# A change to a kernel

A Trainium2 kernel in raw Bass. Each change is traced through the code before it is run; then its result is given, and at the end why.

## The inputs

From the reference program:

~~~python
D_MODEL = 1024
BATCH = 1
SEQ = 1024
DEPTH = 1
CHUNK = 64
PLE_DIM = 256
NORM_EPS = 1e-6
NEG_INF = -1e30
GLA_HEADS = 4
GLA_DK = 128
GLA_DV = 256
GLA_GATE_RANK = 16
GLA_GATE_TEMP = 16.0
SWA_Q_HEADS = 16
SWA_KV_HEADS = 4
SWA_GROUP = SWA_Q_HEADS // SWA_KV_HEADS
SWA_HEAD_DIM = 64
SWA_WINDOW = 128
SWA_WINDOW_CHUNKS = SWA_WINDOW // CHUNK
PEER_HEADS = 8
PEER_NKEYS = 128
PEER_EXPERTS = PEER_NKEYS * PEER_NKEYS
PEER_QDIM = 256
PEER_HALF = PEER_QDIM // 2
PEER_TOPK = 16
PEER_TOKEN_BLOCK = 128
IN_SIZES = (GLA_HEADS * GLA_DK, GLA_HEADS * GLA_DK, GLA_HEADS * GLA_DV, GLA_HEADS * GLA_DV, GLA_GATE_RANK,
            SWA_Q_HEADS * SWA_HEAD_DIM, SWA_KV_HEADS * SWA_HEAD_DIM, SWA_KV_HEADS * SWA_HEAD_DIM)
IN_OFFSETS = tuple(sum(IN_SIZES[:i + 1]) for i in range(len(IN_SIZES) - 1))
IN_WIDTH = sum(IN_SIZES)
kernel_name = 'hybrid_gla_swa_peer_block'
_drawn_inputs = setup_inputs
def setup_inputs(seed: int = 0) -> dict:
    key = jax.random.key(seed)
    ks = jax.random.split(key, 24)
    f32 = jnp.float32
    L = DEPTH
    D = D_MODEL
    def nrm(k, shape, scale):
        return jax.random.normal(k, shape, f32) * scale
    def gain(k, shape):
        return 1.0 + 0.02 * jax.random.normal(k, shape, f32)
    return {
        'x': nrm(ks[0], (BATCH, SEQ, D), 1.0),
        'p': nrm(ks[1], (DEPTH, BATCH, SEQ, PLE_DIM), 1.0),
        'norm_mix': gain(ks[2], (L, D)),
        'w_in': nrm(ks[3], (L, D, IN_WIDTH), D ** -0.5),
        'w_gla_a2': nrm(ks[4], (L, GLA_GATE_RANK, GLA_HEADS * GLA_DK), GLA_GATE_RANK ** -0.5),
        'b_gla_a': 1.0 + nrm(ks[5], (L, GLA_HEADS * GLA_DK), 0.1),
        'gla_onorm': gain(ks[6], (L, GLA_DV)),
        'swa_sinks': nrm(ks[7], (L, SWA_Q_HEADS), 0.5),
        'w_gla_out': nrm(ks[8], (L, GLA_HEADS * GLA_DV, D), (GLA_HEADS * GLA_DV) ** -0.5),
        'w_swa_out': nrm(ks[9], (L, SWA_Q_HEADS * SWA_HEAD_DIM, D), (SWA_Q_HEADS * SWA_HEAD_DIM) ** -0.5),
        'w_branch_gate': nrm(ks[10], (L, D, 2 * D), D ** -0.5),
        'b_branch_gate': nrm(ks[11], (L, 2 * D), 0.02),
        'w_out': nrm(ks[12], (L, D, D), D ** -0.5),
        'norm_ffn': gain(ks[13], (L, D)),
        'peer_wq': nrm(ks[14], (L, D, PEER_HEADS * PEER_QDIM), D ** -0.5),
        'peer_subkeys': nrm(ks[15], (L, 2, PEER_NKEYS, PEER_HALF), PEER_HALF ** -0.5),
        'peer_u': nrm(ks[16], (L, PEER_EXPERTS, D), D ** -0.5),
        'peer_v': nrm(ks[17], (L, PEER_EXPERTS, D), 0.2),
        'norm_ple': gain(ks[18], (L, D)),
        'w_ple_gate': nrm(ks[19], (L, D, D), D ** -0.5),
        'w_ple_proj': nrm(ks[20], (L, PLE_DIM, D), PLE_DIM ** -0.5),
        'norm_final': gain(ks[21], (D,)),
    }
def setup_inputs(seed=0):
    import zlib
    import numpy as np
    out = dict(_drawn_inputs(seed))
    spreads = {}
    factors = {'norm_mix': 3.431,
     'b_gla_a': 2.963,
     'gla_onorm': 16.121,
     'swa_sinks': 64.0,
     'b_branch_gate': 8.0,
     'norm_ffn': 34.016,
     'norm_ple': 64.0,
     'norm_final': 7.544}
    for name, (base, spread) in spreads.items():
        noise = np.random.default_rng([zlib.crc32(name.encode()), seed]).standard_normal(out[name].shape)
        drawn = base * np.exp(spread * noise) if base else spread * noise
        out[name] = __import__('jax').numpy.asarray(drawn.astype(out[name].dtype))
    for name, factor in factors.items():
        out[name] = (out[name] * factor).astype(out[name].dtype)
    return out
~~~

## The kernel

This version passes the check below. Parts that the changes do not touch are left out, as marked.

~~~python
from contextlib import ExitStack
import numpy as np
import concourse.bass as bass
from concourse import mybir
ALU = mybir.AluOpType
ACT = mybir.ActivationFunctionType
AX = mybir.AxisListType
F32 = mybir.dt.float32
U32 = mybir.dt.uint32
P = 128
D = 1024
KT = D // P
SEQ = 1024
NTILE = SEQ // P
CHUNK = 64
EPS = 1e-6
GH, GDK, GDV, GRANK, GTEMP = 4, 128, 256, 16, 16.0
QH, KVH, HD = 16, 4, 64
GROUP = QH // KVH
BAND = 3 * CHUNK
FAR = 1e33
NH, NK, TOPK = 8, 128, 16
NHEAD = NTILE * NH
LOW = -3.0e38
SEGS = (1, 2, 2, 2, 1)
NSEG = len(SEGS)
TT = max(SEGS)
SEG = TT * P
AT = [sum(SEGS[:s]) for s in range(NSEG)]
PW = 256
RS = 3
US, VS, DS = 6, 8, 3
TK = 11
STEPS = TOPK // 2
VLAG = STEPS + 1
UEND = NHEAD * STEPS
VEND = UEND + VLAG
AHEAD = 2 * STEPS
HOSTED = {2: 0, 3: 1, 4: 2}
TAIL = ["T0", "T1", "pg0", "pg1", "pg2", "pg3", "pp", "T2"]
def front_names(s):
    two = SEGS[s] == 2
    names = ["nx", "hT0", "hT1", "ga", "gk0", "gk1", "la", "gv0", "gv1", "gv2", "gv3", "gq0", "gq1", "u0",
             "gr0", "gr1", "gr2", "gr3", "o0", "sk", "sv", "t0"]
    names += ["sq0", "o1", "sq1", "sq2", "t1", "sq3"] if two else ["sq0", "sq1", "sq2", "sq3"]
    names += TAIL if s in HOSTED else []
    if two:
        names += ["lg0", "bgg0", "ex0", "bgg1", "lg1", "glo0", "va0", "ex1", "bgg2", "lg2", "glo1", "va1", "ex2",
                  "bgg3", "lg3", "glo2", "va2", "ex3", "glo3", "va3"]
    else:
        names += ["lg0", "bgg0", "ex0", "bgg1", "lg1", "glo0", "va0", "ex1", "bgg2", "glo1", "va1", "bgg3", "glo2",
                  "glo3"]
    names += ["bgs0", "bgs1", "bgs2", "bgs3", "swo0", "swo1", "swo2", "swo3", "wo0", "wo1", "wo2", "wo3",
              "rt", "hb0", "hb1"]
    return names + [f"wq{j}" for j in range(NH + 1)]
PIECES = ([f"{w}{c}" for w, n in (("gk", 2), ("gv", 4), ("gq", 2), ("gr", 4)) for c in range(n)] + ["sk", "sv"]
          + [f"{w}{c}" for w, n in (("sq", 4), ("bgg", 4), ("glo", 4), ("bgs", 4), ("swo", 4), ("wo", 4), ("wq", NH),
                                    ("pg", 4)) for c in range(n)] + ["pp"])
BEHIND = {"hT0": "nx", "la": "ga", "u0": "la", "o0": "u0", "t0": "o0", "o1": "t0", "t1": "o1", "T1": "T0", "T2": "pp",
          "wo0": "swo3", "rt": "wo3", "hb0": "rt"}
BEHIND.update({f"ex{b}": f"lg{b}" for b in range(4)})
BEHIND.update({f"va{b}": f"ex{b}" for b in range(4)})
def plan():
    found = []
    for s in range(NSEG):
        names = [(HOSTED[s] if n in TAIL else s, n) for n in front_names(s)]
        last = [n for _, n in names].index("wq1")
        due = UEND // NTILE * AT[s] - AHEAD - 2
        begin = found[-1][0] + 1 if found else due - last
        at = {}
        for i, (of, n) in enumerate(names):
            step = begin + i * (due - begin) // last if i <= last else due + i - last
            step = max([step, *list(at.values())[-1:], at.get(BEHIND.get(n), step - 1) + 1])
            at[n] = step
            found.append((step, of, n))
    for s in (NSEG - 2, NSEG - 1):
        begin = UEND // NTILE * (AT[s] + SEGS[s]) + VLAG
        found += [(begin + i, s, n) for i, n in enumerate(TAIL)]
    return found
PLAN = plan()
FIRST, LAST = PLAN[0][0], PLAN[-1][0] + 1
STEP_OF = {(s, n): at for at, s, n in PLAN}
AT_STEP = {}
for _at, _s, _n in PLAN:
    AT_STEP.setdefault(_at, []).append((_s, _n))
def bank_uses(s, n):
    tt = SEGS[s]
    if n in ("hT0", "hT1", "hb0", "hb1", "t0", "t1"):
        return 2
    if n in ("ga", "la"):
        return 1 + tt
    if n == "T1":
        return 4
    if n == "pp":
        return 2 * tt
    if n[:2] == "va":
        return 6
    if n[:2] == "wq":
        return 2 - (n == "wq0") - (n == f"wq{NH}")
    return 1 if n in PIECES else 0
USES_END, _n = {}, 0
for _, _s, _name in PLAN:
    _n += bank_uses(_s, _name)
    USES_END[_s, _name] = _n
def has_vector_part(s, n):
    if n[:2] == "wq":
        return n != "wq0"
    return n in ("nx", "ga", "la", "u0", "o0", "o1", "T0", "pp", "T2", "wo3", "rt") or (
        n == "t0" and SEGS[s] == 2) or n[:2] in ("lg", "ex") or n[:3] in ("glo", "swo")
VEC_ORDER, _n = {}, 0
for _, _s, _name in PLAN:
    if has_vector_part(_s, _name):
        _n += 1
        VEC_ORDER[_s, _name] = _n
LOADS = [((s, n), n, USES_END[s, n] - (1 if n[:2] == "wq" and n != "wq0" else 0)) for _, s, n in PLAN if n in PIECES]
BATCHES = [sum(2 * t for t in SEGS[:s]) for s in range(NSEG + 1)]
def seg_of(i):
    return max(s for s in range(NSEG) if AT[s] <= i)
class Count:
    def __init__(self):
        self.n = 0
    def next(self):
        self.n += 1
        return self.n
def build(nc, a, out):
    with ExitStack() as ctx:
        def sb(name, shape, dt=F32):
            return ctx.enter_context(nc.sbuf_tensor(name, shape, dt))
        def ps(name, shape):
            return ctx.enter_context(nc.psum_tensor(name, shape, F32))
        def sem(name):
            return ctx.enter_context(nc.semaphore(name))
        def dram(name, shape):
            return nc.dram_tensor(name, shape, F32, kind="Internal").ap()
        x1_d = dram("x1_d", (NTILE, P, D))
        ident = sb("ident", [P, P])
        tri = sb("tri", [P, P])
        chunk_of = sb("chunk_of", [P, 2])
        dist = sb("dist", [P, 2, BAND])
        iota16 = sb("iota16", [P, TOPK])
        g_mix = sb("g_mix", [P, KT])
        g_ple = sb("g_ple", [P, KT])
        g_on = sb("g_on", [P, 2])
        b_bg = sb("b_bg", [P, 2 * KT])
        sinks = sb("sinks", [P, QH])
        g_ffn = sb("g_ffn", [P, D])
        wga = sb("wga", [P, KT, GRANK])
        wa2 = sb("wa2", [GRANK + 1, GH * GDK])
        subk = sb("subk", [P, 2, NK])
        eps = sb("eps", [P, 1])
        slab = sb("slab", [P, RS, KT * PW])
        hT = sb("hT", [P, KT, SEG])
        rX = sb("rX", [P, 2048])
        rA = sb("rA", [P, 2048])
        rB = sb("rB", [P, 2048])
        rC = sb("rC", [P, 2048])
        rD = sb("rD", [P, 2048])
        rE = sb("rE", [P, 2048])
        xs = rX[:].rearrange("p (t n) -> p t n", t=TT)
        sl = rX[:, 0:2 * GROUP * BAND].rearrange("p (j n) -> p j n", n=BAND)
        gv = rA[:].rearrange("p (t n) -> p t n", t=TT)
        sqT = rA[:].rearrange("p (f n) -> p f n", f=8)
        yswp = rA[:].rearrange("p (f n) -> p f n", f=8)
        gr = rB[:].rearrange("p (t n) -> p t n", t=TT)
        yswT = rB[:].rearrange("p (f n) -> p f n", f=8)
        ysc = rB[:, 0:1024].rearrange("p (b t n) -> p b t n", b=2, t=TT)
        yglT = rC[:].rearrange("p (f n) -> p f n", f=8)
        h2 = rC[:].rearrange("p (t n) -> p t n", t=TT)
        gqT = rD[:, 0:1024].rearrange("p (h n) -> p h n", h=GH)
        kdec = rD[:, 1024:2048].rearrange("p (t n) -> p t n", t=TT)
        mT = rD[:].rearrange("p (f n) -> p f n", f=8)
        pq = rD[:, 0:1024].rearrange("p (b f n) -> p b f n", b=2, f=2)
        loga = rE[:, 0:1024].rearrange("p (t n) -> p t n", t=TT)
        zs = rE[:, 1024:2048].rearrange("p (t n) -> p t n", t=TT)
        gates = rE[:].rearrange("p (f n) -> p f n", f=8)
        tgate = rX[:].rearrange("p (t n) -> p t n", t=TT)
        thT = rE[:].rearrange("p (f n) -> p f n", f=8)
        g_fin = rE[:, 1024:2048]
        tpT = rD[:, 0:512].rearrange("p (k n) -> p k n", k=2)
        skT = sb("skT", [P, 2, CHUNK + SEG])
        sv = sb("sv", [P, TT + 1, KVH * HD])
        aT = sb("aT", [GRANK + 1, SEG])
        dec = sb("dec", [P, GH, 2 * TT])
        state = sb("state", [P, 2, GH, GDV])
        stat_x = sb("stat_x", [P, 3, TT])
        stat_h = sb("stat_h", [P, 2, 3, TT])
        stat_t = sb("stat_t", [P, 3, 2 * TT])
        gstat = sb("gstat", [P, 3, GH])
        otok = sb("otok", [P, GH * GDV])
        yglp = otok[:].rearrange("p (b f n) -> p b f n", b=2, f=2)
        probs = sb("probs", [P, 2 * GROUP, 256])
        junk = probs[:, :, CHUNK:CHUNK + P]
        pT = sb("pT", [P, GROUP, 2, P])
        ths = [pT[:].rearrange("p j b n -> p (j b) n"), probs[:, :, CHUNK:CHUNK + P]]
        sm = sb("sm", [P, 5, 2 * GROUP])
        tX = sb("tX", [P, TT, D])
        ubuf = sb("ubuf", [P, US, D])
        vbuf = sb("vbuf", [P, VS, D])
        hbuf = sb("hbuf", [P, 2, D])
        acc = sb("acc", [P, D])
        diag = sb("diag", [P, DS, P])
        vals = sb("vals", [P, 2, NH, 2, TOPK])
        lidx = sb("lidx", [P, 2, NH, 2, TOPK], U32)
        lidf = sb("lidf", [P, 2, TOPK])
        tv = sb("tv", [P, TOPK])
        negmax = sb("negmax", [P, 1])
        pos = sb("pos", [P, TOPK], U32)
        posi = sb("posi", [P, 2, TOPK], U32)
        posf = sb("posf", [P, 2, TOPK])
        hot = sb("hot", [P, 2, TOPK, TOPK])
        cand = hot[:, 0].rearrange("p i j -> p (i j)")
        picked = sb("picked", [P, 2, TOPK])
        idx = sb("idx", [P, 4, TOPK], U32)
        gexp = sb("gexp", [P, 4, TOPK])
        gsum = sb("gsum", [P, 4, 1])
        ginv = sb("ginv", [P, 2, 1])
        dots = sb("dots", [P, 3, TOPK])
        bank = ps("bank", [P, 2, 512])
        wide = ps("wide", [P, 4, 512])
        ysum = ps("ysum", [P, 2, 512])
        const_in = sem("const_in")
        setup = sem("setup")
        x_in = sem("x_in")
        xres_in = sem("xres_in")
        slab_in = [sem(f"slab_in{i}") for i in range(RS)]
        bank_full = sem("bank_full")
        emptied = sem("emptied")
        vec_step = sem("vec_step")
        vec_done = sem("vec_done")
        squared = sem("squared")
        root_done = sem("root_done")
        scaled = sem("scaled")
        tail_scaled = sem("tail_scaled")
        gate_step = sem("gate_step")
        u_full = sem("u_full")
        o_full = sem("o_full")
        logit_full = sem("logit_full")
        window_exp = sem("window_exp")
        x1_out = sem("x1_out")
        h_in = sem("h_in")
        h_ready = sem("h_ready")
        tX_in = sem("tX_in")
        topk_step = sem("topk_step")
        topk_exp = sem("topk_exp")
        idx_ready = sem("idx_ready")
        u_in = [sem(f"u_in{i}") for i in range(US)]
        v_in = [sem(f"v_in{i}") for i in range(VS)]
        u_used = sem("u_used")
        v_used_dve = sem("v_used_dve")
        v_used_pe = sem("v_used_pe")
        gelu_done = sem("gelu_done")
        wts_step = sem("wts_step")
        diag_done = sem("diag_done")
        x2_step = sem("x2_step")
        x2_done = sem("x2_done")
        tp_in = sem("tp_in")
        gfin_in = sem("gfin_in")
        tail_out = [sem(f"tail_out{i}") for i in range(2)]
        consts = [(ident[:], a["ident"]), (tri[:], a["tri"]), (chunk_of[:], a["chunk_of"]),
                  (dist[:], a["dist"]), (iota16[:], a["iota16"].partition_broadcast(P)),
                  (g_mix[:], a["g_mix"]), (g_ple[:], a["g_ple"]), (g_on[:], a["g_on"]),
                  (b_bg[:], a["b_bg"]), (sinks[:], a["sinks"].partition_broadcast(P)),
                  (g_ffn[:], a["g_ffn"].partition_broadcast(P)), (wga[:], a["wga"]),
                  (wa2[:], a["wa2"]), (subk[:], a["subk"])]
        CONST_READY = 16 * len(consts)
        SETUP = 6
        x_t = a["x"].rearrange("(t p) d -> p t d", p=P)
        out_t = out.rearrange("(t p) d -> t p d", p=P)
        uw = [wide[:, 2 * b:2 * b + 2, :].rearrange("p b (h n) -> p (b h) n", h=2) for b in range(2)]
        ow = uw[0]
        def vector_done(eng, now, s, n):
            assert STEP_OF[s, n] < STEP_OF[now], (now, s, n)
            eng.wait_ge(vec_done, VEC_ORDER[s, n])
        def last_batch(s):
            return 2 * SEGS[s] - 1
        block = ctx.enter_context(nc.Block())
        @block.sync
        def _(sp):
            def tiles(t, s):
                return t[AT[s]:AT[s] + SEGS[s]].rearrange("t p d -> p t d")
            def x_rows(s):
                return x_t[:, AT[s]:AT[s] + SEGS[s], :]
            loaded = Count()
            def weights_for(n):
                while loaded.n < len(LOADS) and STEP_OF[LOADS[loaded.n][0]] <= n:
                    m = loaded.next() - 1
                    _, name, _ = LOADS[m]
                    if m >= RS:
                        sp.wait_ge(bank_full, LOADS[m - RS][2])
                    sp.dma_start(slab[:, m % RS, :], a["slabs"][PIECES.index(name)]).then_inc(slab_in[m % RS], 16)
            def after_stage(at, s, n):
                if at == 1 and n == f"ex{last_batch(s)}":
                    sp.wait_ge(window_exp, WEXP * BATCHES[s + 1])
                    sp.dma_start(xs[:, 0:SEGS[s], :], x_rows(s)).then_inc(xres_in, 16)
                if at == 2 and n == "wo3":
                    sp.wait_ge(vec_done, VEC_ORDER[s, "wo3"])
                    sp.dma_start(tiles(x1_d, s), xs[:, 0:SEGS[s], :]).then_inc(x1_out, 16)
                if at == 2 and n == "rt" and s + 1 < NSEG:
                    sp.wait_ge(x1_out, 16 * (s + 1))
                    sp.wait_ge(vec_done, VEC_ORDER[s, "rt"])
                    sp.dma_start(xs[:, 0:SEGS[s + 1], :], x_rows(s + 1)).then_inc(x_in, 16)
                if at == 0 and n == "T0":
                    host = [h for h in HOSTED if HOSTED[h] == s]
                    if host:
                        sp.wait_ge(bank_full, USES_END[host[0], "sq3"])
                    elif s == NSEG - 2:
                        sp.wait_ge(bank_full, USES_END[NSEG - 1, f"wq{NH}"])
                    else:
                        sp.wait_ge(bank_full, USES_END[s - 1, "pp"])
                    sp.dma_start(tpT[:, :, 0:SEGS[s] * P], a["pT"][:, :, AT[s] * P:(AT[s] + SEGS[s]) * P]
                                 ).then_inc(tp_in, 16)
                if at == 1 and n == "pg3":
                    sp.wait_ge(bank_full, USES_END[s, "pg3"])
                    sp.dma_start(g_fin, a["g_fin"].partition_broadcast(P)).then_inc(gfin_in, 16)
                if at == 2 and n == "T2":
                    sp.wait_ge(vec_done, VEC_ORDER[s, "T2"])
                    t0 = AT[s]
                    for t in range(SEGS[s]):
                        sp.dma_start(out_t[t0 + t], tX[:, (t0 + t) % 2, :]).then_inc(tail_out[(t0 + t) % 2], 16)
            sp.dma_start(xs[:, 0:SEGS[0], :], x_rows(0)).then_inc(x_in, 16)
            for dst, src in consts:
                sp.dma_start(dst, src).then_inc(const_in, 16)
            for n in range(FIRST, LAST + 2):
                i, at = divmod(n + AHEAD, UEND // NTILE)
                if at == 0 and 0 <= i < NTILE:
                    sp.wait_ge(x1_out, 16 * (seg_of(i) + 1))
                    if i >= 2:
                        sp.wait_ge(u_used, (i - 1) * NH * TOPK)
                    sp.dma_start(hbuf[:, i % 2, :], x1_d[i]).then_inc(h_in, 16)
                i, at = divmod(n - 62, UEND // NTILE)
                if at == 0 and 0 <= i < NTILE:
                    if i >= 2:
                        sp.wait_ge(tail_out[i % 2], 16 * (i // 2))
                    sp.dma_start(tX[:, i % 2, :], x1_d[i]).then_inc(tX_in, 16)
                for at in range(4):
                    for s, name in AT_STEP.get(n - at, []):
                        after_stage(at, s, name)
                weights_for(n + 2)
            assert loaded.n == len(LOADS)
            for slot in range(2):
                sp.wait_ge(tail_out[slot], 16 * NTILE // 2)
        @block.gpsimd
        def _(pool):
            def gather(rows, dst, b, k, done):
                nc.gpsimd.indirect_dma_start(
                    out=dst, out_offset=None, in_=rows,
                    in_offset=bass.IndirectOffsetOnAxis(ap=idx[:, b, k:k + 1], axis=0)).then_inc(done, 16)
            for n in range(0, VEND):
                for at in (2 * n, 2 * n + 1):
                    if n < UEND:
                        g, k = divmod(at, TOPK)
                        if k == 0:
                            pool.wait_ge(idx_ready, g + 1)
                        if at >= US:
                            pool.wait_ge(u_used, at - US + 1)
                        gather(a["u"], ubuf[:, at % US, :], g % 4, k, u_in[at % US])
                for at in (2 * (n - VLAG), 2 * (n - VLAG) + 1):
                    if n >= VLAG:
                        g, k = divmod(at, TOPK)
                        if at >= VS:
                            pool.wait_ge(v_used_pe if k % 2 else v_used_dve, (at - VS) // 2 + 1)
                        gather(a["v"], vbuf[:, at % VS, :], g % 4, k, v_in[at % VS])
        @block.tensor
        def _(pe):
            mm = nc.tensor.matmul
            used = Count()
            pieces = Count()
            def bank_for():
                n = used.next() - 1
                if n >= 2:
                    pe.wait_ge(emptied, n - 1)
                return bank[:, n % 2, :]
            def emptied_through(s, n):
                pe.wait_ge(emptied, USES_END[s, n])
            def next_piece():
                n = pieces.next() - 1
                pe.wait_ge(slab_in[n % RS], 16 * (n // RS + 1))
                return slab[:, n % RS, :].rearrange("p (k n) -> p k n", k=KT)
            def turned(src, f0, tt):
                for f in range(f0, f0 + 4, 2):
                    b = bank_for()
                    for g in range(2):
                        for t in range(tt):
                            c0 = (g * tt + t) * P
                            m = nc.tensor.transpose(b[:, c0:c0 + P], src[:, t, (f + g) * P:(f + g) * P + P], ident[:])
                    m.then_inc(bank_full, 1)
            def by_feature(src, tt):
                w = next_piece()
                b = bank_for()
                for g in range(2):
                    for k in range(KT):
                        m = mm(b[:, g * tt * P:(g + 1) * tt * P], w[:, k, g * P:g * P + P], src[:, k, 0:tt * P],
                               start=(k == 0), stop=(k == KT - 1))
                m.then_inc(bank_full, 1)
            def by_token(src, tt):
                w = next_piece()
                b = bank_for()
                for t in range(tt):
                    for k in range(KT):
                        m = mm(b[:, t * PW:t * PW + PW], src[:, k, t * P:t * P + P], w[:, k, :],
                               start=(k == 0), stop=(k == KT - 1))
                m.then_inc(bank_full, 1)
            def u_of(t):
                for half in range(2):
                    r0 = half * CHUNK
                    for h in range(GH):
                        m = mm(uw[half][:, h, :], kdec[r0:r0 + CHUNK, t, h * GDK:h * GDK + GDK],
                               gv[r0:r0 + CHUNK, t, h * GDV:h * GDV + GDV], start=True, stop=True)
                    m.then_inc(u_full, 1)
            def o_of(t):
                for half in range(2):
                    r0 = half * CHUNK
                    c0 = t * P + r0
                    for h in range(GH):
                        m = mm(ow[r0:r0 + CHUNK, h, :], gqT[:, h, c0:c0 + CHUNK], state[:, half, h, :],
                               start=True, stop=True)
                m.then_inc(o_full, 1)
            def turn_o():
                for odd in range(2):
                    b = bank_for()
                    for j in range(4):
                        f = 2 * j + odd
                        m = nc.tensor.transpose(b[:, j * P:j * P + P], otok[:, f * P:f * P + P], ident[:])
                    m.then_inc(bank_full, 1)
            def logits(batch):
                t = batch // 2
                for e in range(2):
                    g = 2 * (batch % 2) + e
                    r0 = (g % 2) * HD
                    for j in range(GROUP):
                        o = wide[:, 2 * e + j // 2, (j % 2) * BAND:(j % 2) * BAND + BAND]
                        m = mm(o, sqT[r0:r0 + HD, (g // 2) * GROUP + j, t * P:t * P + P],
                               skT[r0:r0 + HD, g // 2, t * P:t * P + BAND], start=True, stop=True)
                m.then_inc(logit_full, 1)
            def values(batch):
                t = batch // 2
                for e in range(2):
                    g = 2 * (batch % 2) + e
                    r0 = (g % 2) * HD
                    for half in range(2):
                        b = bank_for()
                        for j in range(2):
                            for blk in range(2):
                                c0 = (2 * j + blk) * P
                                m = nc.tensor.transpose(b[:, c0:c0 + P], probs[:, GROUP * e + 2 * half + j,
                                                                              blk * P:blk * P + P], ident[:])
                        m.then_inc(bank_full, 1)
                    pe.wait_ge(emptied, used.n)
                    b = bank_for()
                    for blk in range(2):
                        m = mm(b[r0:r0 + HD, :], sv[:, t + blk, g * HD:g * HD + HD], pT[:, :, blk, :],
                               start=(blk == 0), stop=(blk == 1))
                    m.then_inc(bank_full, 1)
            def stage(s, n):
                tt, now = SEGS[s], (s, n)
                kind, c = (n[:-1], int(n[-1])) if n[-1].isdigit() else (n, 0)
                if kind == "hT":
# ... lines 458 to 559 left out
            def add_row(m):
                at = 2 * m + 1
                i, within = divmod(m, UEND // NTILE)
                if within == 0 and i:
                    pe.wait_ge(x2_done, i)
                pe.wait_ge(diag_done, m + 1)
                pe.wait_ge(v_in[at % VS], (at // VS + 1) * 16)
                for c in range(2):
                    ins = mm(ysum[:, c, :], diag[:, m % DS, :], vbuf[:, at % VS, c * 512:c * 512 + 512],
                             start=(within == 0), stop=(within == UEND // NTILE - 1))
                ins.then_inc(v_used_pe, 1)
# ... lines 571 to 579 left out
        def _(act):
# ... lines 581 to 584 left out
            def full():
                n = used.next()
                act.wait_ge(bank_full, n)
                return bank[:, (n - 1) % 2, :]
            def copied(dst, src, **kw):
                fn(dst, src, kw.pop("func", ACT.Copy), **kw).then_inc(emptied, 1)
            def square_sums(pieces):
                for src, dst in pieces:
                    if squares.n:
                        act.wait_ge(squared, squares.n)
                    squares.next()
                    fn(junk[:, 0:src.shape[-1] // P, :], src.rearrange("p (j n) -> p j n", n=P), ACT.Square,
                       accum_out=dst).then_inc(squared, 1)
                act.wait_ge(squared, squares.n)
            def root(dst, src, width):
                fn(dst, src, ACT.Sqrt, bias=eps[:], scale=1.0 / width).then_inc(root_done, 1)
            def pair(dst, f, tt, **kw):
                copied(dst[:, f:f + 2, 0:tt * P], full()[:, 0:2 * tt * P].rearrange("p (f n) -> p f n", f=2), **kw)
            def rows(dst, c, tt, **kw):
                copied(dst[:, 0:tt, c * PW:c * PW + PW], full()[:, 0:tt * PW].rearrange("p (t n) -> p t n", t=tt), **kw)
            def scaled_pair(dst, f, tt, gain, **kw):
                b = full()
                for g in range(2):
                    m = fn(dst[:, f + g, 0:tt * P], b[:, g * tt * P:(g + 1) * tt * P], ACT.Copy,
                           scale=gain[:, f + g:f + g + 1])
                m.then_inc(emptied, 1)
            def sigmoids(f, b0, tt):
                b = full()
                for g in range(2):
                    m = fn(gates[:, f + g, 0:tt * P], b[:, g * tt * P:(g + 1) * tt * P], ACT.Sigmoid,
                           bias=b_bg[:, b0 + f + g:b0 + f + g + 1])
                m.then_inc(emptied, 1)
            def window_exps():
                for j in range(2 * GROUP):
                    fn(probs[:, j, CHUNK:256], sl[:, j, :], ACT.Exp, bias=sm[:, 1, j:j + 1],
                       accum_out=sm[:, 3, j:j + 1]).then_inc(window_exp, 1)
                fn(sm[:, 4, :], sm[:, 2, :], ACT.Exp).then_inc(window_exp, 1)
            def window_out(batch):
                t = batch // 2
                for e in range(2):
                    g = 2 * (batch % 2) + e
                    r0 = (g % 2) * HD
                    for half in range(2):
                        copied(pT[:, 2 * half:2 * half + 2, :, :].rearrange("p j b n -> p (j b) n"),
                               full().rearrange("p (j n) -> p j n", n=P))
                    copied(yswT[r0:r0 + HD, (g // 2) * GROUP:(g // 2) * GROUP + GROUP, t * P:t * P + P],
                           full()[r0:r0 + HD, :].rearrange("p (j n) -> p j n", j=GROUP))
            def turn_o(t):
                for odd in range(2):
                    copied(yglT[:, odd:8:2, t * P:t * P + P], full().rearrange("p (f n) -> p f n", f=4),
                           scale=g_on[:, odd:odd + 1])
            def stage(s, n):
                tt, now = SEGS[s], (s, n)
                kind, c = (n[:-1], int(n[-1])) if n[-1].isdigit() else (n, 0)
                if n == "nx":
# ... lines 640 to 690 left out
                elif kind == "bgg":
                    if c == 0 and s in HOSTED:
                        vector_done(act, now, HOSTED[s], "T2")
                    sigmoids(2 * c, 0, tt)
                elif kind == "ex":
# ... lines 696 to 723 left out
                elif n == "T0":
                    act.wait_ge(x2_done, AT[s] + tt)
                    square_sums([(tX[:, (AT[s] + t) % 2, :], stat_t[:, 0, t:t + 1]) for t in range(tt)])
                    root(stat_t[:, 1, 0:tt], stat_t[:, 0, 0:tt], D)
                elif n == "T1":
                    vector_done(act, now, s, "T0")
                    for t in range(tt):
                        fn(ths[t], tX[:, (AT[s] + t) % 2, :].rearrange("p (f n) -> p f n", n=P), ACT.Copy,
                           scale=stat_t[:, 2, t:t + 1]).then_inc(tail_scaled, 1)
                    for f in range(0, KT, 2):
# ... lines 734 to 745 left out
            def peer_exp(m):
                act.wait_ge(topk_step, TK * m + 6)
                if m >= 4:
                    act.wait_ge(wts_step, 2 * (m - 3))
                fn(gexp[:, m % 4, :], tv[:], ACT.Exp, bias=negmax[:], accum_out=gsum[:, m % 4, :]).then_inc(topk_exp, 1)
            def gelu(g):
                act.wait_ge(u_used, (g + 1) * TOPK)
                fn(dots[:, g % 3, :], dots[:, g % 3, :], ACT.Gelu_apprx_tanh).then_inc(gelu_done, 1)
            def diagonal(m):
                g, k = divmod(2 * m + 1, TOPK)
                act.wait_ge(wts_step, 2 * (g + 1))
                if m >= DS:
                    act.wait_ge(v_used_pe, m - DS + 1)
                fn(diag[:, m % DS, :], ident[:], ACT.Copy, scale=dots[:, g % 3, k:k + 1]).then_inc(diag_done, 1)
# ... lines 760 to 773 left out
        def _(dve):
# ... lines 775 to 778 left out
            def step(ins):
                steps.next()
                ins.then_inc(vec_step, 1)
            def settle():
                if steps.n:
                    dve.wait_ge(vec_step, steps.n)
            def inverse(dst, src):
                dve.wait_ge(root_done, roots.next())
                step(v.reciprocal(dst, src))
            def states(s, t):
                for half in range(2):
                    settle()
                    dve.wait_ge(u_full, 2 * (AT[s] + t) + half + 1)
                    for h in range(GH):
                        step(v.scalar_tensor_tensor(
                            out=state[:, half, h, :], in0=state[:, 1 - half, h, :],
                            scalar=dec[:, h, 2 * t + half:2 * t + half + 1], in1=uw[half][:, h, :],
                            op0=ALU.mult, op1=ALU.add))
            def gated_o(t):
                inverse(gstat[:, 2, :], gstat[:, 1, :])
                settle()
                for h in range(GH):
                    step(v.scalar_tensor_tensor(
                        out=otok[:, h * GDV:h * GDV + GDV], in0=ow[:, h, :], scalar=gstat[:, 2, h:h + 1],
                        in1=gr[:, t, h * GDV:h * GDV + GDV], op0=ALU.mult, op1=ALU.mult))
# ... lines 804 to 819 left out
            def normed_probs(s, batch):
                dve.wait_ge(window_exp, WEXP * (BATCHES[s] + batch + 1))
                step(v.tensor_tensor(sm[:, 3, :], sm[:, 3, :], sm[:, 4, :], ALU.add))
                settle()
                step(v.reciprocal(sm[:, 4, :], sm[:, 3, :]))
                settle()
                step(v.tensor_tensor(probs[:, :, CHUNK:256], probs[:, :, CHUNK:256],
                                     sm[:, 4, :].unsqueeze(2).broadcast_to([P, 2 * GROUP, BAND]), ALU.mult))
            def largest(s, h):
                lists = []
                for t in range(SEGS[s]):
                    for half in range(2):
                        slot = (AT[s] + t) % 2
# ... lines 833 to 845 left out
            def stage(s, n):
                tt = SEGS[s]
                kind, c = (n[:-1], int(n[-1])) if n[-1].isdigit() else (n, 0)
                if bank_uses(s, n):
# ... lines 850 to 896 left out
                elif n == "T0":
                    inverse(stat_t[:, 2, 0:tt], stat_t[:, 1, 0:tt])
                elif n == "pp":
                    xt = [tX[:, (AT[s] + t) % 2, :].rearrange("p (f n) -> p f n", n=P) for t in range(tt)]
                    for t in range(tt):
                        step(v.tensor_tensor(ths[t], ths[t], tgate[:, t, :].rearrange("p (f n) -> p f n", n=P), ALU.mult))
                    settle()
                    for t in range(tt):
                        step(v.tensor_tensor(xt[t], xt[t], ths[t], ALU.add))
                    settle()
                    for t in range(tt):
                        step(v.scalar_tensor_tensor(out=ths[t], in0=xt[t], scalar=1.0, in1=xt[t], op0=ALU.mult,
                                                    op1=ALU.mult, accum_out=stat_t[:, 0, TT + t:TT + t + 1]))
                elif n == "T2":
                    inverse(stat_t[:, 2, TT:TT + tt], stat_t[:, 1, TT:TT + tt])
                    settle()
                    dve.wait_ge(gfin_in, 16 * (s + 1))
                    for t in range(tt):
                        row = tX[:, (AT[s] + t) % 2, :]
                        step(v.scalar_tensor_tensor(out=row, in0=row, scalar=stat_t[:, 2, TT + t:TT + t + 1],
                                                    in1=g_fin, op0=ALU.mult, op1=ALU.mult))
                settle()
                dve.sem_inc(vec_done, 1)
            def topk(m, j):
                base = TK * m
                slot, h = m // NH % 2, m % NH
                val = vals[:, slot, h]
                if base + j:
                    dve.wait_ge(topk_step, base + j)
                if j == 0:
                    ins = v.tensor_tensor(cand.rearrange("p (i j) -> p i j", i=TOPK),
                                          val[:, 0, :].unsqueeze(2).broadcast_to([P, TOPK, TOPK]),
                                          val[:, 1, :].unsqueeze(1).broadcast_to([P, TOPK, TOPK]), ALU.add)
                elif j == 1:
                    if m:
                        dve.wait_ge(topk_exp, m)
                    ins = v.max(tv[:, 0:8], cand)
                elif j == 2:
                    ins = v.max_index(pos[:, 0:8], tv[:, 0:8], cand)
                elif j == 3:
                    ins = v.match_replace(cand, tv[:, 0:8], cand, LOW)
                elif j == 4:
                    ins = v.max(tv[:, 8:16], cand)
                elif j == 5:
                    v.max_index(pos[:, 8:16], tv[:, 8:16], cand)
                    ins = v.tensor_scalar(negmax[:], tv[:, 0:1], -1.0, None, ALU.mult)
                elif j == 6:
                    v.tensor_scalar(posi[:, 0], pos[:], 4, None, ALU.logical_shift_right)
                    v.tensor_scalar(posi[:, 1], pos[:], 15, None, ALU.bitwise_and)
                    ins = v.tensor_copy(lidf[:], lidx[:, slot, h])
                elif j == 7:
                    ins = v.tensor_copy(posf[:], posi[:])
                elif j == 8:
                    ins = v.tensor_tensor(hot[:], iota16[:].unsqueeze(1).unsqueeze(1).broadcast_to([P, 2, TOPK, TOPK]),
                                          posf[:].unsqueeze(3).broadcast_to([P, 2, TOPK, TOPK]), ALU.is_equal)
                elif j == 9:
                    ins = v.tensor_tensor(hot[:], hot[:], lidf[:].unsqueeze(2).broadcast_to([P, 2, TOPK, TOPK]), ALU.mult)
                else:
                    ins = v.tensor_reduce(picked[:].rearrange("p q k -> p (q k)"),
                                          hot[:].rearrange("p q k i -> p (q k) i"), AX.X, ALU.add)
                ins.then_inc(topk_step, 1)
            def numbers(m):
                dve.wait_ge(topk_step, TK * (m + 1))
                if m >= 4:
                    dve.wait_ge(v_used_pe, (m - 3) * STEPS)
                    dve.wait_ge(v_used_dve, (m - 3) * STEPS)
                v.scalar_tensor_tensor(out=idx[:, m % 4, :], in0=picked[:, 0, :], scalar=float(NK),
                                       in1=picked[:, 1, :], op0=ALU.mult, op1=ALU.add).then_inc(idx_ready, 1)
            def topk_at(n, at):
                m, within = divmod(2 * n + at, TOPK)
                if 0 <= m + 2 < NHEAD:
                    if within < TK:
                        topk(m + 2, within)
                    elif within == TK:
                        numbers(m + 2)
            def norm_rows(i):
                s = seg_of(i)
                dve.wait_ge(h_in, 16 * (i + 1))
                v.scalar_tensor_tensor(out=hbuf[:, i % 2, :], in0=hbuf[:, i % 2, :],
                                       scalar=stat_h[:, s % 2, 2, i - AT[s]:i - AT[s] + 1],
                                       in1=g_ffn[:], op0=ALU.mult, op1=ALU.mult).then_inc(h_ready, 1)
            def dot(at):
                g, k = divmod(at, TOPK)
                i = g // NH
                if at % (NH * TOPK) == 0:
                    dve.wait_ge(h_ready, i + 1)
                if g >= 3 and k == 0:
                    dve.wait_ge(diag_done, (g - 2) * STEPS)
                dve.wait_ge(u_in[at % US], (at // US + 1) * 16)
                row = ubuf[:, at % US, :]
                v.scalar_tensor_tensor(out=row, in0=row, scalar=1.0, in1=hbuf[:, i % 2, :], op0=ALU.mult, op1=ALU.mult,
                                       accum_out=dots[:, g % 3, k:k + 1]).then_inc(u_used, 1)
            def weights(g):
                dve.wait_ge(topk_exp, g + 1)
                v.reciprocal(ginv[:, g % 2, :], gsum[:, g % 4, :]).then_inc(wts_step, 1)
                dve.wait_ge(gelu_done, g + 1)
                dve.wait_ge(wts_step, 2 * g + 1)
                v.scalar_tensor_tensor(out=dots[:, g % 3, :], in0=dots[:, g % 3, :], scalar=ginv[:, g % 2, :],
                                       in1=gexp[:, g % 4, :], op0=ALU.mult, op1=ALU.mult).then_inc(wts_step, 1)
            def add_row(m):
                at = 2 * m
                g, k = divmod(at, TOPK)
                i, within = divmod(m, UEND // NTILE)
                if k == 0:
                    dve.wait_ge(wts_step, 2 * (g + 1))
                if m:
                    dve.wait_ge(v_used_dve, m)
                if within == 0 and i:
                    dve.wait_ge(x2_done, i)
                dve.wait_ge(v_in[at % VS], (at // VS + 1) * 16)
                weight = dots[:, g % 3, k:k + 1]
                if within == 0:
                    ins = v.tensor_scalar(acc[:], vbuf[:, at % VS, :], weight, None, ALU.mult)
                else:
                    ins = v.scalar_tensor_tensor(out=acc[:], in0=vbuf[:, at % VS, :], scalar=weight, in1=acc[:],
                                                 op0=ALU.mult, op1=ALU.add)
                ins.then_inc(v_used_dve, 1)
            def second_residual(i):
                last = (i + 1) * (UEND // NTILE)
                dve.wait_ge(v_used_dve, last)
                dve.wait_ge(tX_in, 16 * (i + 1))
                row = tX[:, i % 2, :]
                v.tensor_tensor(row, row, acc[:], ALU.add).then_inc(x2_step, 1)
                dve.wait_ge(v_used_pe, last)
                dve.wait_ge(x2_step, i + 1)
                halves = row.rearrange("p (c n) -> p c n", c=2)
                v.tensor_tensor(halves, halves, ysum[:], ALU.add).then_inc(x2_done, 1)
            v.memset(eps[:], EPS).then_inc(setup, 1)
            v.memset(aT[:], 1.0).then_inc(setup, 1)
            v.memset(skT[:, :, 0:CHUNK], 0.0).then_inc(setup, 1)
            v.memset(sv[:, 0, :], 0.0).then_inc(setup, 1)
            v.memset(probs[:], 0.0).then_inc(setup, 1)
            v.memset(state[:, 1], 0.0).then_inc(setup, 1)
            dve.wait_ge(setup, SETUP)
            dve.wait_ge(const_in, CONST_READY)
            for n in range(FIRST, LAST + 1):
                for at in range(2):
                    if 0 <= n < UEND:
                        dot(2 * n + at)
                    topk_at(n, at)
                if VLAG <= n < VEND:
                    add_row(n - VLAG)
                for s, name in AT_STEP.get(n - 1, []):
                    if has_vector_part(s, name):
                        stage(s, name)
                if n % STEPS == 0 and 1 <= n // STEPS <= NHEAD:
                    weights(n // STEPS - 1)
                i, within = divmod(n + 8, UEND // NTILE)
                if within == 0 and 0 <= i < NTILE:
                    norm_rows(i)
                i, within = divmod(n - VLAG + 1, UEND // NTILE)
                if within == 0 and 1 <= i <= NTILE:
                    second_residual(i - 1)
WEXP = 2 * GROUP + 1
def shape_tables():
    q = np.arange(P)[:, None]
    k = np.arange(P)[None, :]
    tri = ((q // CHUNK == k // CHUNK) & (q > k)).astype(np.float32)
    chunk_of = (q // CHUNK == np.arange(2)[None, :]).astype(np.float32)
    col = np.arange(BAND)[None, :]
    near = (col // CHUNK == q // CHUNK) | (col // CHUNK == q // CHUNK + 1)
    far = np.abs(q - (col - CHUNK)).astype(np.float32)
    later = np.where(near, far, FAR).astype(np.float32)
    first = np.where(near & (col >= CHUNK), far, FAR).astype(np.float32)
    return {"ident": np.eye(P, dtype=np.float32), "tri": tri, "chunk_of": chunk_of,
            "dist": np.stack([first, later], 1), "iota16": np.arange(TOPK, dtype=np.float32)}
def kernel(**inputs):
    import concourse.bacc as bacc
    from concourse.bass_utils import run_bass_kernel_spmd
    a = {k: np.asarray(v) for k, v in inputs.items()}
    def feature_major(g, n):
        return np.ascontiguousarray(g.reshape(n, P).T)
    def by_rows(w):
        return w.reshape(-1, P, w.shape[1]).transpose(1, 0, 2).reshape(P, -1)
    w = a["w_in"][0]
    at = np.cumsum([0, 512, 512, 1024, 1024, GRANK, 1024, 256, 256])
    gq, gk, gvw, grw, ga, sq, sk, svw = (w[:, at[i]:at[i + 1]] for i in range(8))
    order = [4 * (2 * (f // GROUP) + half) + f % GROUP for f in range(8) for half in range(2)]
    sq = sq.reshape(D, QH, HD)[:, order].reshape(D, D)
    swo = a["w_swa_out"][0].reshape(QH, HD, D)[order].reshape(D, D)
    bg, glo, wo, wq, pg = a["w_branch_gate"][0], a["w_gla_out"][0], a["w_out"][0], a["peer_wq"][0], a["w_ple_gate"][0]
    parts = {"gk": gk, "gv": gvw, "gq": gq, "gr": grw, "sk": sk, "sv": svw, "sq": sq, "bgg": bg[:, :D], "glo": glo,
             "bgs": bg[:, D:], "swo": swo, "wo": wo, "wq": wq, "pg": pg}
    slabs = np.zeros((len(PIECES), P, KT * PW), np.float32)
    for n, name in enumerate(PIECES):
        if name == "pp":
            slabs[n] = by_rows(a["w_ple_proj"][0])
        else:
            kind, c = (name[:-1], int(name[-1])) if name[-1].isdigit() else (name, 0)
            slabs[n] = by_rows(parts[kind][:, c * PW:c * PW + PW])
    arrays = {
        "x": a["x"].reshape(SEQ, D), "slabs": slabs,
        "pT": a["p"].reshape(SEQ, 2, P).transpose(2, 1, 0),
        "g_mix": feature_major(a["norm_mix"][0], KT), "g_ple": feature_major(a["norm_ple"][0], KT),
        "g_on": feature_major(a["gla_onorm"][0], 2), "b_bg": feature_major(a["b_branch_gate"][0], 2 * KT),
        "sinks": a["swa_sinks"][0], "g_ffn": a["norm_ffn"][0], "g_fin": a["norm_final"],
        "wga": by_rows(ga).reshape(P, KT, GRANK),
        "wa2": np.concatenate([a["w_gla_a2"][0], a["b_gla_a"]], 0),
        "subk": a["peer_subkeys"][0].transpose(2, 0, 1),
        "u": a["peer_u"][0], "v": a["peer_v"][0], **shape_tables(),
    }
    arrays = {k: np.ascontiguousarray(v) for k, v in arrays.items()}
    nc = bacc.Bacc("TRN2", target_bir_lowering=False, num_devices=1)
    aps = {k: nc.dram_tensor(f"in_{k}", v.shape, F32, kind="ExternalInput").ap() for k, v in arrays.items()}
    out = nc.dram_tensor("out_0", (SEQ, D), F32, kind="ExternalOutput").ap()
    build(nc, aps, out)
    r = run_bass_kernel_spmd(nc, [{f"in_{k}": v for k, v in arrays.items()}], core_ids=[0])
    return r.results[0]["out_0"].reshape(1, SEQ, D)
~~~

## The check

Each version is built for the chip and then run in the instruction-level simulator with its race detector on. The run must end, and the outputs must be finite and agree with the reference within bounds. A version can fail by a data race, a semaphore race, a deadlock, NaN or inf, wrong values, a read of memory that it has not written, or a refusal by the build. The simulator fills memory that was never written with NaN and refuses most reads of bytes that still belong to an earlier tile. The race detector takes semaphore waits and drains, with what follows from them, as order. Queue order serves between TensorE's matmuls and transposes, except in the row-tile case below; on another engine it does not order a compute instruction's write after an earlier compute instruction's read, whatever the distance. It also counts as data races, when nothing orders them, two engines on one PSUM bank and 32-partition quadrant, reads included; two matmuls from different row tiles of one tiling mode into one bank and quadrant; and two Pool instructions in which different Q7 cores both read or both write the same 16 partitions, the cores being counted from each operand's start partition. A wait on an engine's compute instruction covers its earlier compute instructions. Most reads of SBUF or PSUM bytes last written under another tensor's name are refused, padding included.

## Change 1, to the kernel above

~~~diff
--- before.py
+++ after.py
@@ -22,7 +22,7 @@
 NH, NK, TOPK = 8, 128, 16
 NHEAD = NTILE * NH
 LOW = -3.0e38
-SEGS = (1, 2, 2, 2, 1)
+SEGS = (2, 2, 2, 2)
 NSEG = len(SEGS)
 TT = max(SEGS)
 SEG = TT * P
@@ -36,7 +36,7 @@
 UEND = NHEAD * STEPS
 VEND = UEND + VLAG
 AHEAD = 2 * STEPS
-HOSTED = {2: 0, 3: 1, 4: 2}
+HOSTED = {2: 0, 3: 1}
 TAIL = ["T0", "T1", "pg0", "pg1", "pg2", "pg3", "pp", "T2"]
 def front_names(s):
     two = SEGS[s] == 2
~~~

### Trace

1. Hunk 1: `SEGS` goes from (1,2,2,2,1) to (2,2,2,2). That alters `NSEG` (5 to 4), `AT` (now 0,2,4,6), `BATCHES` (0,4,8,12,16), `PLAN`, `USES_END`, `VEC_ORDER` and `LOADS`. `TT`=2 and `SEG`=256 stay. Hunk 2: `HOSTED` becomes {2:0, 3:1}, which touches the tail steps, the T0 waits in sync, `tX`, `rX`, `rD`, `rE` and `probs`.

2. Space and shapes: every tile is sized by `TT`, `SEG` or constants. No allocation changes. With `tt`=2, `b[:, t * PW:...]` covers 512 fp32, exactly one bank, as the Trainium skill's PSUM page allows.

3. Plan by hand. Without a host, wq1 has index 64; with one, 72. Segment 0: `due`=-18, `begin`=-82, one name per step, wq8 at -11. Segment 1: `begin`=-10, `due`=110, wq8 at 117. Segment 2: `begin`=118, `due`=238, step 118+i*120//72, wq8 at 245. Segment 3: `begin`=246, `due`=366, wq8 at 373. Spacing is never below one step, so each `BEHIND` pair is strictly ordered.

4. Final tails: `for s in (NSEG - 2, NSEG - 1)` gives s=2 from 64*6+9=393 to 400, and s=3 from 521 to 528. Tails 0 and 1 come from the hosts. Each segment has exactly one tail and `PLAN` stays in step order; `LAST`=529.

5. Can tail 0 start before its tiles exist? T0 has index 28: 118+46=164. It waits `x2_done` 2, raised by `second_residual(1)` at n=136. Tail 1: T0 at 292, tile 3 done at 264. Tail 2: T0 at 393, tile 5 done at 392. Tail 3: 521 against 520. All producers are scheduled earlier.

6. Does the sync queue block on a store that it issues later? `tX` tile i loads at n=62+64i behind `tail_out[i % 2], 16 * (i // 2)`. Tile 2 at n=190 needs the store of tile 0; T2 has index 35, step 118+58=176, stored at n=178. Tile 3 at 254 needs tile 1, stored at 178 also. Tile 4 at 318 needs T2 of segment 1: 246+58=304, stored at 306. Tile 6 at 446 needs T2 at 400, stored at 402. No cycle here.

7. Stream buffers: `hbuf` tile i loads at 64i-16 after `x1_out` 16*(seg+1). Segment 0: wo3 at -23, store at -21, load at -16. Segment 1: wo3 at 100, store 102, load 112. Segment 3: wo3 at 246+111=357, store 359, load 368. All issued first.

8. Sync T0 waits: s=0 uses host 2, s=1 host 3, both sq3. s=2 equals `NSEG - 2` and waits for `USES_END[3, wq8]`, step 373, before 393. s=3 waits for `USES_END[2, "pp"]`. The keys exist. `tp_in` and `gfin_in` rise in order 0,1,2,3, matching `16 * (s + 1)`.

9. Assertion: `vector_done(act, now, HOSTED[s], "T2")` at bgg0, index 37: segment 2 has 179 against 176, segment 3 has 307 against 304. It holds.

10. Top-k lists: segment 1 writes both `vals` slots from wq1, step 110, vector part n=111. Head 15's last read, `numbers(15)`, is at n=109; `topk(16,0)` starts at n=112, after the write. The same distances hold for 238 and 366. `stat_h` slot 0 is rewritten in segment 2 near 231, while tile 1's `norm_rows` ran at n=56.

11. Does tail 2 overwrite `rX` while x1 is being stored? Sync waits `x1_out` 64 at n=368, then loads `tX` tile 5 at n=382; `tX_in`, the residual and `x2_done` 6 lead ACT past T0. That chain orders the `tgate` writes after the store's read.

12. Weight slabs: `weights_for(n + 2)` waits for the use three pieces back. In segment 0, sync waits for ex3 (index 45) at index 46; loads through index 47 are already issued, and ex3's needs bgg3 and glo2 are at 41 and 43. `xs` reload precedes wo0 at index 56.

13. The first segment now has a second tile. `states` alternates halves from the zeroed `state[:, 1]`, and `u_full` counts use `AT[s] + t`. The choice between `dist` 0 and 1 for tile 1 sits in `biased`, and the carry of `skT` and `sv` in `stage`; those lines are left out, so no fault can be drawn from them.

14. Weighing: the riskiest new access is the `tX` reload of tile 2 at n=190, closed by `sp.wait_ge(tail_out[i % 2], 16 * (i // 2))` with the store already issued at n=178. No printed line leads to a failure; the forecast is a pass, with the left-out segment-0 mask choice as the remaining doubt.

Verdict before the run: it passes the check (chance of passing: 84 in 100).

### Result

The version failed with a semaphore race.

~~~text
SemaphoreRace: DVE (I-26415) waits for semaphore $123 tX_in >= 112, which can be met by SP (I-541) (incremented it to 112) and also by SP (I-543) (incremented it to 128): on hardware the wait may pass after either.
~~~

## Trying a fix

The message sets DVE's wait `tX_in >= 112`, that of `second_residual(6)`, against SP's loads of tile 6 (to 112) and tile 7 (to 128). SP issues them at n=446 and n=510. Tile 7's load waits only for `tail_out[1]` at 48, tile 5's store. The new `SEGS` puts tile 5 in segment 2, stored at n=402, before tile 6 is loaded; formerly tiles 5 and 6 shared a segment, so that store followed `x2_done` 7. No other SP wait falls between the two loads. Loads 3 and 5 still have the later `vec_done` waits of wo3. It is enough here that the load of tile i follows the residual of tile i-1. `x2_done` at i supplies this, and one guard at the load covers every pair.

~~~diff
--- before.py
+++ after.py
@@ -332,4 +332,6 @@
                     if i >= 2:
                         sp.wait_ge(tail_out[i % 2], 16 * (i // 2))
+                    if i:
+                        sp.wait_ge(x2_done, i)
                     sp.dma_start(tX[:, i % 2, :], x1_d[i]).then_inc(tX_in, 16)
                 for at in range(4):
~~~

Tile 7's load now follows `x2_done` 7, which DVE raises after its wait for 112, so 128 cannot meet that wait. The new wait sits at n=64i+62 and its producer at n=64i+8, with everything the producer needs from SP issued earlier, so no cycle appears. DVE's own `x2_done` waits order the next increment. A second fault in the last tail or a left-out line remains possible; a pass is likelier. Chance of passing: 88 in 100.

The patched version passed the check.

The pass bears out the missing order; the patched version was not run on a chip. The patch cures the fault. For tiles 1 to 6 the new wait repeats order the program already had; for tile 7 it gives up overlap of the load with `second_residual(6)`. `x2_step` at i would also follow the counted wait and ask for less. Another place to mend is `tX_in` itself, one semaphore per slot.

## Why change 1 failed

The rule, where several DMAs each add 16 to one semaphore: an increment that a wait did not count is safe only if ordered after the wait, or after the increments it counted. Before the change, segment 3's T2 was at step 464 and its stores at 466.

The Trainium skill's DMA page says two DMAs in flight on one semaphore can fill a count before the earlier lands, so a chip could add into a partly loaded tile 6.

The trace in hindsight. Step 6 answers its own question rightly, but it stops short. It quoted `tail_out[i % 2], 16 * (i // 2)` and asked only whether sync would block. It did not ask what keeps tile i+1's increment behind the wait for tile i on the shared `tX_in`, and it left out tiles 5 and 7. The plan of step 4 places the store that frees tile 7's slot (n=402), and the printed loops place tile 7's load (n=510) and the wait (n=456).

Earlier pairs are covered. For tiles 4 and 5, the `vec_done` wait for segment 3's wo3 (step 357) lies between the loads at 318 and 382 and follows the residual at 328.

Step 14 chose the slot-reuse data hazard as the riskiest access; that line does protect the slot, but not the count. Its claim that no printed line leads to a failure is false: the printed `tX` loads and `second_residual` do. Step 10 names the wrong reader, harmlessly: `numbers(15)` reads `picked`, and head 15's last read of its lists is `topk(15, 6)` at n=107. Step 13's left-out mask is not the cause: the patched version passes without touching it.

To carry over. When a schedule is regrouped and several DMAs increment one semaphore, check for each wait, the last tiles included, what orders the next DMA's issue after that wait, or after the increments it counts; a guard on the alternate buffer slot may be satisfied too early.
